# Retuned pacing of the attention filler work, a new PSUM split for the feed-forward stage, and a relocated gain precompute at start-up

A Trainium2 kernel in Tile, reviewed for correctness before it was run.

## The reference

~~~python
import math
import jax, jax.numpy as jnp
from jax import lax
import numpy as np
D_MODEL = 1024
BATCH = 1
SEQ = 1024
DEPTH = 1
D_MIX = D_MODEL
ML_HEADS = 4
ML_DH = 96
ML_W = ML_HEADS * ML_DH
ML_CHUNK = 64
ML_CONV = 4
SB_HEADS = 6
SB_DH = 64
SB_W = SB_HEADS * SB_DH
SB_BLOCK = 128
S5_GROUP_CH = 16
S5_W = D_MIX - ML_W - SB_W
S5_GROUPS = S5_W // S5_GROUP_CH
S5_STATE = 64
S5_DT_MIN = 1e-3
S5_DT_MAX = 1e-1
D_FF = 2816
FFN_CONV = 3
EPS = 1e-6
IN_WIDTHS = (2 * ML_W, ML_W, ML_W, 2 * ML_HEADS, SB_W, SB_W, SB_W, S5_W)
N_IN = 4 * ML_W + 2 * ML_HEADS + 3 * SB_W + S5_W
kernel_name = 'hymba_style_mlstm_stickbreak_s5_hybrid'
def rmsnorm(x, g):
    xf = x.astype(jnp.float32)
    y = xf * lax.rsqrt(jnp.mean(xf * xf, axis=-1, keepdims=True) + EPS)
    return (y * g.astype(jnp.float32)).astype(x.dtype)
def causal_dwconv(x, w):
    K, C = w.shape
    return lax.conv_general_dilated(
        x, w[:, None, :].astype(x.dtype), window_strides=(1,), padding=[(K - 1, 0)],
        dimension_numbers=('NWC', 'WIO', 'NWC'), feature_group_count=C)
def split_cols(z, widths):
    out, off = [], 0
    for w in widths:
        out.append(z[..., off:off + w])
        off += w
    return out
def mlstm(q, k, v, i_pre, f_pre):
    B, L, H, Dh = q.shape
    C = ML_CHUNK
    NC = L // C
    k = k * (Dh ** -0.5)
    qc = q.reshape(B, NC, C, H, Dh)
    kc = k.reshape(B, NC, C, H, Dh)
    vc = v.reshape(B, NC, C, H, Dh)
    ic = i_pre.reshape(B, NC, C, H)
    b = jnp.cumsum(jax.nn.log_sigmoid(f_pre).reshape(B, NC, C, H), axis=2)
    b_tot = b[:, :, -1]
    w_log = b_tot[:, :, None] - b + ic
    m_loc = jnp.max(w_log, axis=2)
    wexp = jnp.exp(w_log - m_loc[:, :, None])
    dC = jnp.einsum('bnchk,bnchv->bnhkv', wexp[..., None] * kc, vc)
    dn = jnp.einsum('bnch,bnchk->bnhk', wexp, kc)
    def step(carry, inp):
        Cs, ns, m = carry
        dC_j, dn_j, m_j, bt_j = inp
        m_new = jnp.maximum(bt_j + m, m_j)
        a = jnp.exp(bt_j + m - m_new)
        c = jnp.exp(m_j - m_new)
        Cn = a[..., None, None] * Cs + c[..., None, None] * dC_j
        nn = a[..., None] * ns + c[..., None] * dn_j
        return (Cn, nn, m_new), (Cs, ns, m)
    init = (jnp.zeros((B, H, Dh, Dh), jnp.float32), jnp.zeros((B, H, Dh), jnp.float32),
            jnp.zeros((B, H), jnp.float32))
    xs = (jnp.moveaxis(dC, 1, 0), jnp.moveaxis(dn, 1, 0), jnp.moveaxis(m_loc, 1, 0), jnp.moveaxis(b_tot, 1, 0))
    _, (C_prev, n_prev, m_prev) = lax.scan(step, init, xs)
    C_prev = jnp.moveaxis(C_prev, 0, 1)
    n_prev = jnp.moveaxis(n_prev, 0, 1)
    m_prev = jnp.moveaxis(m_prev, 0, 1)
    inter_log = b + m_prev[:, :, None]
    Dlog = b[:, :, :, None, :] - b[:, :, None, :, :] + ic[:, :, None, :, :]
    causal = jnp.tril(jnp.ones((C, C), dtype=bool))[None, None, :, :, None]
    Dlog = jnp.where(causal, Dlog, -jnp.inf)
    m_t = jnp.maximum(inter_log, jnp.max(Dlog, axis=3))
    s = jnp.einsum('bnthd,bnshd->bntsh', qc, kc) * jnp.exp(Dlog - m_t[:, :, :, None, :])
    inter_scale = jnp.exp(inter_log - m_t)
    num = (jnp.einsum('bntsh,bnshd->bnthd', s, vc)
           + inter_scale[..., None] * jnp.einsum('bnthk,bnhkv->bnthv', qc, C_prev))
    den = jnp.sum(s, axis=3) + inter_scale * jnp.einsum('bnthk,bnhk->bnth', qc, n_prev)
    h = num / jnp.maximum(jnp.abs(den), jnp.exp(-m_t))[..., None]
    return h.reshape(B, L, H, Dh)
def stick_breaking(q, k, v):
    B, L, H, Dh = q.shape
    scale = Dh ** -0.5
    outs = []
    for blk in range(L // SB_BLOCK):
        q0 = blk * SB_BLOCK
        kv_len = q0 + SB_BLOCK
        z = jnp.einsum('bthd,bshd->bhts', q[:, q0:kv_len], k[:, :kv_len]) * scale
        t_pos = q0 + jnp.arange(SB_BLOCK)
        s_pos = jnp.arange(kv_len)
        causal = s_pos[None, :] < t_pos[:, None]
        log_1mb = jnp.where(causal, jax.nn.log_sigmoid(-z), 0.0)
        suffix = lax.cumsum(log_1mb, axis=3, reverse=True) - log_1mb
        a = jnp.where(causal, jnp.exp(jax.nn.log_sigmoid(z) + suffix), 0.0)
        outs.append(jnp.einsum('bhts,bshd->bthd', a, v[:, :kv_len]))
    return jnp.concatenate(outs, axis=1)
def s5(u, a_re, a_im, log_dt, b_re, b_im, c_re, c_im, d, glu_w, glu_b):
    f32 = jnp.float32
    Bsz, L, _ = u.shape
    ug = u.reshape(Bsz, L, S5_GROUPS, S5_GROUP_CH)
    lam = lax.complex(jnp.minimum(a_re.astype(f32), -1e-4), a_im.astype(f32))
    dt = jnp.exp(log_dt.astype(f32))[:, None]
    lam_bar = jnp.exp(lam * dt)
    b_bar = ((lam_bar - 1.0) / lam)[..., None] * lax.complex(b_re.astype(f32), b_im.astype(f32))
    bu = jnp.einsum('gph,blgh->blgp', b_bar, ug.astype(jnp.complex64))
    a_full = jnp.broadcast_to(lam_bar, bu.shape)
    def combine(e1, e2):
        a1, b1 = e1
        a2, b2 = e2
        return a1 * a2, a2 * b1 + b2
    _, states = lax.associative_scan(combine, (a_full, bu), axis=1)
    y = jnp.einsum('ghp,blgp->blgh', lax.complex(c_re.astype(f32), c_im.astype(f32)), states).real
    y = y + d.astype(f32) * ug
    y = jax.nn.gelu(y.reshape(Bsz, L, S5_W))
    return y * jax.nn.sigmoid(y @ glu_w.astype(f32) + glu_b.astype(f32))
def setup_inputs(seed: int = 0) -> dict:
    key = jax.random.key(seed)
    ks = jax.random.split(key, 32)
    f32 = jnp.float32
    nrm = lambda k, shape: jax.random.normal(k, shape, f32)
    gain = lambda k, shape: 1.0 + 0.02 * nrm(k, shape)
    L_ = DEPTH
    f_bias = jnp.linspace(3.0, 6.0, ML_HEADS, dtype=f32)
    ml_gate_b = jnp.concatenate([0.1 * nrm(ks[5], (L_, ML_HEADS)),
                                 f_bias[None, :] + 0.1 * nrm(ks[6], (L_, ML_HEADS))], axis=-1)
    a_im0 = math.pi * jnp.arange(S5_STATE, dtype=f32)
    return {
        'x': nrm(ks[0], (BATCH, SEQ, D_MODEL)),
        'norm_mix_g': gain(ks[1], (L_, D_MODEL)),
        'w_in': nrm(ks[2], (L_, D_MODEL, N_IN)) * D_MODEL ** -0.5,
        'ml_conv_w': nrm(ks[3], (L_, ML_CONV, 2 * ML_W)) * ML_CONV ** -0.5,
        'ml_conv_b': 0.02 * nrm(ks[4], (L_, 2 * ML_W)),
        'ml_gate_b': ml_gate_b,
        'ml_out_g': gain(ks[7], (L_, ML_HEADS, ML_DH)),
        'sb_q_g': gain(ks[8], (L_, SB_DH)),
        'sb_k_g': gain(ks[9], (L_, SB_DH)),
        'sb_out_g': gain(ks[10], (L_, SB_HEADS, SB_DH)),
        's5_a_re': -0.5 + 0.01 * nrm(ks[11], (L_, S5_GROUPS, S5_STATE)),
        's5_a_im': a_im0 + 0.01 * nrm(ks[12], (L_, S5_GROUPS, S5_STATE)),
        's5_log_dt': jax.random.uniform(ks[13], (L_, S5_GROUPS), f32, math.log(S5_DT_MIN), math.log(S5_DT_MAX)),
        's5_b_re': nrm(ks[14], (L_, S5_GROUPS, S5_STATE, S5_GROUP_CH)) * (2 * S5_GROUP_CH) ** -0.5,
        's5_b_im': nrm(ks[15], (L_, S5_GROUPS, S5_STATE, S5_GROUP_CH)) * (2 * S5_GROUP_CH) ** -0.5,
        's5_c_re': nrm(ks[16], (L_, S5_GROUPS, S5_GROUP_CH, S5_STATE)) * (2 * S5_STATE) ** -0.5,
        's5_c_im': nrm(ks[17], (L_, S5_GROUPS, S5_GROUP_CH, S5_STATE)) * (2 * S5_STATE) ** -0.5,
        's5_d': nrm(ks[18], (L_, S5_GROUPS, S5_GROUP_CH)),
        's5_glu_w': nrm(ks[19], (L_, S5_W, S5_W)) * S5_W ** -0.5,
        's5_glu_b': 0.02 * nrm(ks[20], (L_, S5_W)),
        's5_out_g': gain(ks[21], (L_, S5_W)),
        'w_out': nrm(ks[22], (L_, D_MIX, D_MODEL)) * D_MIX ** -0.5,
        'norm_ffn_g': gain(ks[23], (L_, D_MODEL)),
        'ffn_w_up': nrm(ks[24], (L_, D_MODEL, 2 * D_FF)) * D_MODEL ** -0.5,
        'ffn_conv_w': nrm(ks[25], (L_, FFN_CONV, D_FF)) * FFN_CONV ** -0.5,
        'ffn_w_down': nrm(ks[26], (L_, D_FF, D_MODEL)) * D_FF ** -0.5,
    }
def reference(x, norm_mix_g, w_in, ml_conv_w, ml_conv_b, ml_gate_b, ml_out_g, sb_q_g, sb_k_g, sb_out_g,
              s5_a_re, s5_a_im, s5_log_dt, s5_b_re, s5_b_im, s5_c_re, s5_c_im, s5_d, s5_glu_w, s5_glu_b,
              s5_out_g, w_out, norm_ffn_g, ffn_w_up, ffn_conv_w, ffn_w_down):
    f32 = jnp.float32
    Bsz, L, _ = x.shape
    dtype = x.dtype
    for l in range(DEPTH):
        h = rmsnorm(x, norm_mix_g[l])
        z = h @ w_in[l]
        ml_qk, ml_v, ml_o, ml_if, sb_q, sb_k, sb_v, s5_u = split_cols(z, IN_WIDTHS)
        qk = jax.nn.silu(causal_dwconv(ml_qk, ml_conv_w[l]) + ml_conv_b[l])
        mq, mk = qk[..., :ML_W], qk[..., ML_W:]
        gates = (ml_if + ml_gate_b[l]).astype(f32)
        hm = mlstm(mq.reshape(Bsz, L, ML_HEADS, ML_DH).astype(f32),
                   mk.reshape(Bsz, L, ML_HEADS, ML_DH).astype(f32),
                   ml_v.reshape(Bsz, L, ML_HEADS, ML_DH).astype(f32),
                   gates[..., :ML_HEADS], gates[..., ML_HEADS:])
        hm = rmsnorm(hm, ml_out_g[l]).reshape(Bsz, L, ML_W) * jax.nn.sigmoid(ml_o.astype(f32))
        sq = rmsnorm(sb_q.reshape(Bsz, L, SB_HEADS, SB_DH).astype(f32), sb_q_g[l])
        sk = rmsnorm(sb_k.reshape(Bsz, L, SB_HEADS, SB_DH).astype(f32), sb_k_g[l])
        hs = stick_breaking(sq, sk, sb_v.reshape(Bsz, L, SB_HEADS, SB_DH).astype(f32))
        hs = rmsnorm(hs, sb_out_g[l]).reshape(Bsz, L, SB_W)
        h5 = s5(s5_u.astype(f32), s5_a_re[l], s5_a_im[l], s5_log_dt[l], s5_b_re[l], s5_b_im[l],
                s5_c_re[l], s5_c_im[l], s5_d[l], s5_glu_w[l], s5_glu_b[l])
        h5 = rmsnorm(h5, s5_out_g[l])
        mix = jnp.concatenate([hm, hs, h5], axis=-1).astype(dtype)
        x = x + mix @ w_out[l]
        h = rmsnorm(x, norm_ffn_g[l])
        up = h @ ffn_w_up[l]
        g, v = up[..., :D_FF], up[..., D_FF:]
        g = causal_dwconv(g, ffn_conv_w[l])
        x = x + (jax.nn.silu(g) * v) @ ffn_w_down[l]
    return x
_first_inputs = setup_inputs
def setup_inputs(seed=0):
    import zlib
    import numpy as np
    out = dict(_first_inputs(seed))
    spreads = {}
    factors = {'norm_mix_g': 2.875,
     'ml_conv_b': 8.0,
     'ml_out_g': 8.0,
     'sb_q_g': 8.0,
     'sb_k_g': 8.0,
     'sb_out_g': 5.699,
     's5_a_re': 8.0,
     's5_c_re': 2.685,
     's5_c_im': 2.699,
     's5_glu_b': 8.0,
     's5_out_g': 6.369,
     'norm_ffn_g': 4.755}
    for name, (base, spread) in spreads.items():
        noise = np.random.default_rng([zlib.crc32(name.encode()), seed]).standard_normal(out[name].shape)
        drawn = base * np.exp(spread * noise) if base else spread * noise
        out[name] = __import__('jax').numpy.asarray(drawn.astype(out[name].dtype))
    for name, factor in factors.items():
        out[name] = (out[name] * factor).astype(out[name].dtype)
    return out
_narrow_inputs = setup_inputs
def setup_inputs(seed=0):
    out = dict(_narrow_inputs(seed))
    wider = {'ml_conv_b': 3.59, 'ml_out_g': 4.33, 'sb_out_g': 3.84, 's5_a_re': 12.0, 's5_out_g': 3.92}
    for name, times in wider.items():
        mean = out[name].mean()
        out[name] = (mean + times * (out[name] - mean)).astype(out[name].dtype)
    return out
_drawn_inputs = setup_inputs
def setup_inputs(seed=0):
    import zlib
    import numpy as np
    out = dict(_drawn_inputs(seed))
    spreads = {}
    factors = {}
    for name, (base, spread) in spreads.items():
        noise = np.random.default_rng([zlib.crc32(name.encode()), seed]).standard_normal(out[name].shape)
        drawn = base * np.exp(spread * noise) if base else spread * noise
        out[name] = __import__('jax').numpy.asarray(drawn.astype(out[name].dtype))
    for name, factor in factors.items():
        out[name] = (out[name] * factor).astype(out[name].dtype)
    return out
~~~

## The kernel before

This version read memory that it had not written, or went out of bounds:

~~~text
RuntimeError: Attempt to read data for sbuf tensor prm_82 (id: 7) accessed memory that's uninitialized
~~~

Parts that the change does not touch are left out, as marked.

~~~python
from contextlib import ExitStack
import numpy as np
import concourse.bacc as bacc
import concourse.bass as bass
import concourse.tile as tile
from concourse import mybir
from concourse.bass_utils import run_bass_kernel_spmd
F32 = mybir.dt.float32
F32R = mybir.dt.float32r
BF16 = mybir.dt.bfloat16
I32 = mybir.dt.int32
AF = mybir.ActivationFunctionType
ALU = mybir.AluOpType
AX = mybir.AxisListType
PSUM = bass.MemoryType.PSUM
DRAM = bass.MemoryType.DRAM
P = 128
T = 1024
NT = T // P
D = 1024
KD = D // P
EPS = 1e-6
NEG = -1e30
MLH, MLD = 4, 96
SBH, SBD = 6, 64
S5G, S5H, S5P = 16, 16, 64
CH = 8
NCH = T // CH
FF = 2816
NF = FF // P
FG = 2
EARLY = 2
VO_FIRST, VO_EACH = 19.0, 3.4
GATE_AT = 6
FILL = (8,.6,.7,.5)
AHEAD, BEHIND = 3, 1
MIX_ORDER = (3, 4, 5, 6, 7, 0, 1, 2)
RELU_ACT = (1, 4, 7)
COPY_ACT = range(9)
O_QK, O_V, O_O, O_IF, O_SQ, O_SK, O_SV, O_U = 0, 768, 1152, 1536, 1544, 1928, 2312, 2696
PRM = {}
_n = 0
for _name, _w in (
    ("gmix", KD), ("gffn", KD), ("mlg", 3), ("sbg", 3), ("s5g", 2), ("glub", 2),
    ("convw", 24), ("convb", 6), ("gateb", 8), ("qg", 1), ("kg", 1), ("fconv", NF * 3),
):
    PRM[_name] = (_n, _n + _w)
    _n += _w
NPRM = _n
P5 = {}
_n = 0
for _name, _w in (
    ("are", 8), ("aim", 8), ("ldt", 8), ("bre", 128), ("bim", 128), ("cre", 128), ("cim", 128),
    ("dd", 128),
# ... lines 55 to 58 left out
CST = {}
# ... lines 60 to 65 left out
NCST = _n
# ... lines 67 to 69 left out
class Kernel:
# ... lines 71 to 74 left out
    def pool(self, name, bufs=1, side=None, space=None):
        st = ExitStack()
        self.open.append(st)
        kw = {} if space is None else {"space": space}
        p = st.enter_context(self.tc.tile_pool(name=name, bufs=bufs, side=side, **kw))
        return st, p
    def tt(self, out, a, b, op, eng=None):
        (eng or self.nc.vector).tensor_tensor(out=out, in0=a, in1=b, op=op)
    def mul(self, out, a, b, eng=None):
        self.tt(out, a, b, ALU.mult, eng)
    def add(self, out, a, b, eng=None):
        self.tt(out, a, b, ALU.add, eng)
    def sub(self, out, a, b, eng=None):
        self.tt(out, a, b, ALU.subtract, eng)
    def ts(self, out, a, s1, op0, s2=None, op1=None, eng=None):
        kw = {} if op1 is None else {"op1": op1}
        (eng or self.nc.vector).tensor_scalar(out=out, in0=a, scalar1=s1, scalar2=s2, op0=op0, **kw)
# ... lines 92 to 100 left out
    def rsqrt(self, y, ss, v, t, mean, eps):
        self.ts(v, ss, mean, ALU.mult, eps, ALU.add)
        self.act(t, v, AF.Ln)
        self.act(y, t, AF.Exp, scale=-0.5)
        self.stt(t, y, -0.5, y, ALU.mult, ALU.mult)
        self.mul(t, t, v)
        self.stt(y, t, 1.5, y, ALU.add, ALU.mult)
    def wunit(self, src, n, eng=None):
        with self.tc.high_priority():
            return self.wunit_(src, n, eng)
    def wunit_(self, src, n, eng, step=512):
        nc = self.nc
        raw = self.wp.tile([P, 512], F32, tag="wr", name="wr", bufs=3)
        hi = self.wp.tile([P, 512], F32R, tag="wh", name="wh", bufs=6)
        lo = self.wp.tile([P, 512], F32R, tag="wl", name="wl", bufs=6)
# ... lines 116 to 134 left out
    def tok_units(self, group, N, src, evict, per=2):
        for t in range(NT):
            ps = self.pj.tile([P, 512], F32, tag="pj", name="pj")
# ... lines 138 to 157 left out
    def feat_units(self, group, src, evict, ks=range(KD)):
        for m in range(2):
            for half in range(2):
                ps = self.pj.tile([P, 512], F32, tag="pj", name="pj")
# ... lines 162 to 170 left out
    def rstd_rows(self, S, col, R, tmp_pool, mean, dtag="rs_d"):
        nc = self.nc
        ps = self.tr.tile([P, 512], F32, tag="tr", name="tr")
        for t in range(NT):
            nc.tensor.matmul(out=ps[:, t:t + 1], lhsT=S[:, t * P:(t + 1) * P], rhs=self.ones[:, 0:1], start=True, stop=True)
        v = tmp_pool.tile([P, NT], F32, tag="rs_v", name="rs_v")
        t_ = tmp_pool.tile([P, NT], F32, tag="rs_t", name="rs_t")
        self.rsqrt(col, ps[:, :NT], v, t_, mean, EPS)
        dg = tmp_pool.tile([P, NT, P], F32, tag=dtag, name="rs_d")
        for t in range(NT):
            self.ts(dg[:, t, :], self.ident, col[:, t:t + 1], ALU.mult)
        for half in range(2):
            ps = self.tr.tile([P, 512], F32, tag="tr", name="tr")
            nc.tensor.matmul(out=ps, lhsT=self.ones, rhs=dg[:, half * 4:half * 4 + 4, :], start=True, stop=True)
            nc.scalar.copy(out=R[:, half * 512:half * 512 + 512], in_=ps)
    def run(self, upto="all"):
        nc, a = self.nc, self.a
        L, Rt = "left", "right"
        st_c, cp = self.pool("const", side=L)
        st_w, self.wp = self.pool("wst", side=L)
        st_h, hp = self.pool("hT", side=L)
        st_d, self.dram = self.pool("dram", space=DRAM)
        st_tr, self.tr = self.pool("tr", bufs=2, space=PSUM)
        st_pj, self.pj = self.pool("pj", bufs=2, space=PSUM)
        st_pz, self.pz = self.pool("pz", bufs=3, space=PSUM)
        st_pv, self.pv = self.pool("pv", bufs=1, space=PSUM)
        self.st_pj, self.st_pz, self.st_pv = st_pj, st_pz, st_pv
        st_k, keep = self.pool("keep", side=Rt)
        cst = cp.tile([P, NCST], F32, name="cst")
        prm = cp.tile([P, NPRM], F32, name="prm")
        self.prm = lambda n: prm[:, PRM[n][0]:PRM[n][1]]
        C = lambda n: cst[:, CST[n][0]:CST[n][1]]
        self.ident, self.flip, self.last, self.triu = C("ident"), C("flip"), C("last"), C("triu")
        self.delta = C("delta")
        self.ones = cp.tile([P, P], F32, name="ones")
        nc.vector.memset(self.ones, 1.0)
        self.identb = cp.tile([P, P], BF16, name="identb")
        self.sbmask = cp.tile([P, P], BF16, name="sbmask")
        self.mlmask = cp.tile([P, P], BF16, name="mlmask")
        self.R = cp.tile([P, T], F32, name="R")
        self.col = cp.tile([P, NT], F32, name="col")
        hT = [(hp.tile([P, T], F32R, name=f"hh{k}"), hp.tile([P, T], F32R, name=f"hl{k}")) for k in range(KD)]
        self.hT = hT
        self.h5 = [keep.tile([P, T], F32, name=f"h5{m}") for m in range(2)]
        self.sbv = sbv = [keep.tile([P, SBH * SBD], F32, name=f"sbv{j}") for j in range(NT)]
        self.gz = keep.tile([P, NT, 8], F32, name="gz")
        st_e, ep = self.pool("s5", side=Rt)
        p5 = ep.tile([P, NP5], F32, name="p5")
        st_x, xp = self.pool("xst", side=L)
        S2 = ep.tile([P, 2, T], F32, tag="AB", name="S2")
        S = [S2[:, i, :] for i in range(2)]
        ugroup = []
        gm = self.prm("gmix")
        self.act(self.col, self.ones[:, 0:NT], AF.Square)
        self.qg8 = cp.tile([P, 1], F32, name="qg8")
        self.ts(self.qg8, self.prm("qg"), SBD ** -0.5, ALU.mult)
        for k in range(KD):
            xk = xp.tile([P, T], F32, tag="xk", name="xk", bufs=KD)
            cuts = [slice(0, T)] if k else [slice(0, 512), slice(512, T)]
            for c in cuts:
                nc.sync.dma_start(out=xk[:, c], in_=a["xT"][k][:, c])
                if k == 0 and c.start == 0:
                    nc.sync.dma_start(out=prm, in_=a["prm"])
                    ugroup.append(self.wunit_(a["w_u"][0], 512, None, 256))
            if k and k % 2 == 0:
                ugroup.append(self.wunit_(a["w_u"][k // 2], 512, None))
            if k == 1:
                nc.sync.dma_start(out=p5, in_=a["p5"])
            if k == 5:
                nc.sync.dma_start(out=cst, in_=a["cst"])
            for c in cuts:
                self.act(hT[k][0][:, c], xk[:, c], AF.Copy, scale=gm[:, k:k + 1])
                self.stt(hT[k][1][:, c], xk[:, c], gm[:, k:k + 1], hT[k][0][:, c].bitcast(F32), ALU.mult, ALU.subtract)
            if k < 2:
                self.act(S[k], xk, AF.Square)
            else:
                sq = ep.tile([P, T], F32, tag=f"t{k % 2}", name="sq")
                self.act(sq, xk, AF.Square)
                self.add(S[k % 2], S[k % 2], sq, (nc.gpsimd, nc.vector)[k % 2])
        self.add(S[0], S[0], S[1])
        NV = SBH * SBD
        vgroup = []
        for k in range(KD):
            raw = self.wp.tile([P, 512], F32, tag="wr", name="wr", bufs=3)
            nc.sync.dma_start(out=raw[:, :NV + 8], in_=a["w_vg"][k])
            w = xp.tile([P, 2, 512], F32, tag="xk", name="wvg", bufs=KD)
            hi, lo = (w[:, i, :NV + 8].bitcast(F32R) for i in range(2))
            nc.vector.tensor_copy(out=hi, in_=raw[:, :NV + 8])
            self.sub(lo, raw[:, :NV + 8], hi.bitcast(F32))
            vgroup.append((hi, lo))
        nc.vector.tensor_copy(out=self.identb, in_=self.ident)
        nc.vector.tensor_copy(out=self.sbmask, in_=C("sbmask"))
        nc.vector.tensor_copy(out=self.mlmask, in_=C("mlmask"))
        s5 = self.s5_prep(ep, p5)
        ups = {}
        for m in range(2):
            for half in range(2):
                pool, tag = (self.pv, "pv") if (m, half) == (1, 1) else (self.pz, "pz")
                ups[m, half] = pool.tile([P, 512], F32, tag=tag, name="ups")
        for k in range(KD):
# ... lines 271 to 277 left out
        self.ud = self.dram.tile([2, P, T], F32, name="ud")
        for m in range(2):
            um = ep.tile([P, CH, NCH], F32, tag="DC"[m], name="um")
# ... lines 281 to 287 left out
        def put_v(t, ps):
            self.act(sbv[t], ps[:, :NV], AF.Copy, scale=self.col[:, t:t + 1])
            self.stt(self.gz[:, t, :], ps[:, NV:NV + 8], self.col[:, t:t + 1], self.prm("gateb"), ALU.mult, ALU.add)
        self.tok_major(vgroup, NV + 8, hT, put_v, 1)
        st_x.close()
# ... lines 293 to 297 left out
        self.vt = [vp.tile([P, MLH, MLD + 1], F32, name=f"vt{c}") for c in range(NT)]
# ... lines 299 to 310 left out
        self.sg = op.tile([P, NT, MLH * MLD], F32, name="sg")
# ... lines 312 to 352 left out
    def mix_parts(self, st_h):
# ... lines 354 to 356 left out
        self.mix = mix = [(mx.tile([P, T], F32R, name=f"mh{k}"), mx.tile([P, T], F32R, name=f"ml{k}")) for k in range(KD)]
        def turned(k):
            src = [self.sg[:, t, :] for t in range(NT)] if k < 3 else self.sbv
            gain = self.prm("mlg" if k < 3 else "sbg")[:, k % 3:k % 3 + 1]
            hi, lo = mix[k]
            for half in range(2):
                cols = slice(half * 512, half * 512 + 512)
                ps = self.tr.tile([P, 512], F32, tag="tr", name="tr")
                for q in range(4):
                    nc.tensor.transpose(out=ps[:, q * P:(q + 1) * P], in_=src[half * 4 + q][:, (k % 3) * P:(k % 3 + 1) * P], identity=self.ident)
                self.act(hi[:, cols], ps, AF.Copy, scale=gain)
                self.stt(lo[:, cols], ps, gain, hi[:, cols].bitcast(F32), ALU.mult, ALU.subtract)
        for k in (3, 4, 5):
            yield k
# ... lines 371 to 380 left out
    def mixed(self, st_r):
        nc, a = self.nc, self.a
        mix = self.mix
        for st in st_r:
            st.close()
        st_x2, xp = self.pool("x2", side="right")
        self.x2 = [xp.tile([P, T], F32, name=f"x2_{k}") for k in range(KD)]
        self.g2 = [(xp.tile([P, T], F32R, name=f"gh{k}"), xp.tile([P, T], F32R, name=f"gl{k}")) for k in range(KD)]
        st_y, yp = self.pool("x2t", side="right")
        S = yp.tile([P, T], F32, name="S2")
        gf = self.prm("gffn")
        for p in range(4):
            g = self.wgroup(a["w_out"][p])
            def evict(m, half, ps):
                n = 2 * p + m
                hs = slice(half * 512, half * 512 + 512)
                res = yp.tile([P, 512], F32, tag="res", name="res", bufs=3)
# ... lines 398 to 401 left out
                self.act(hi[:, hs], x2, AF.Copy, scale=gf[:, n:n + 1])
                self.stt(lo[:, hs], x2, gf[:, n:n + 1], hi[:, hs].bitcast(F32), ALU.mult, ALU.subtract)
                if n == 0:
                    self.act(S[:, hs], x2, AF.Square)
                else:
                    sq = yp.tile([P, 512], F32, tag="sq2", name="sq2", bufs=2)
# ... lines 408 to 413 left out
            for ks, n in ((MIX_ORDER[:5], 0), (MIX_ORDER[5:], 15)):
                for m in range(2):
                    for half in range(2):
                        if n == 0:
                            pool, tag = (self.pj, "pj") if m == 0 else (self.pz, "pz")
                            first[m, half] = pool.tile([P, 512], F32, tag=tag, name="first")
                        run(self.mm3_steps(first[m, half], self.feat_pairs(g, m, half, mix, ks), n, 24))
                        if n:
                            evict(m, half, first[m, half])
        for half in range(2):
            hs = slice(half * 512, half * 512 + 512)
            ps = self.tr.tile([P, 512], F32, tag="tr", name="tr")
            nc.tensor.matmul(out=ps, lhsT=self.ones, rhs=S[:, hs], start=True, stop=True)
            v, t_ = (yp.tile([P, 512], F32, tag=n, name=n) for n in ("rs_v", "rs_t"))
            self.rsqrt(self.R[:, hs], ps, v, t_, 1.0 / D, EPS)
        st_y.close()
        self.st_mx.close()
    def ffn(self):
        nc, a = self.nc, self.a
        for st in (self.st_pv, self.st_pz, self.st_pj):
            st.close()
        st_f, fp = self.pool("ffn", side="left")
        st_pf, pf = self.pool("pf", bufs=1, space=PSUM)
        st_pd, pd = self.pool("pd", bufs=2, space=PSUM)
        R = self.R
        cw = self.prm("fconv").rearrange("p (m i) -> p m i", i=3)
        gs = [fp.tile([P, T + 2], F32, name=f"gs{i}") for i in range(2)]
        for g_ in gs:
            nc.vector.memset(g_[:, 0:2], 0.0)
        def up(f):
            g = self.wgroup(a["w_up"][f])
            pad = gs[f % 2]
            tv = fp.tile([P, T], F32, tag="tv", name="tv", bufs=2)
            for m in range(2):
                for half in range(2):
                    hs = slice(half * 512, half * 512 + 512)
                    ps = pf.tile([P, 512], F32, tag=f"pf{m}{half}", name="pf")
                    self.mm3(ps, self.feat_pairs(g, m, half, self.g2))
                    dst = pad[:, 2 + half * 512:2 + half * 512 + 512] if m == 0 else tv[:, hs]
                    self.mul(dst, ps, R[:, hs])
            c = fp.tile([P, T], F32, tag="cv", name="cv", bufs=2)
            self.act(c, pad[:, 0:T], AF.Copy, scale=cw[:, f, 0:1])
            for i in range(1, 3):
                self.stt(c, pad[:, i:i + T], cw[:, f, i:i + 1], c, ALU.mult, ALU.add)
            self.act(c, c, AF.Silu)
            self.mul(tv, c, tv, nc.gpsimd)
            hi = fp.tile([P, T], F32R, tag="ah", name="ah", bufs=2 * FG)
            lo = fp.tile([P, T], F32R, tag="al", name="al", bufs=2 * FG)
# ... lines 462 to 464 left out
        def wdown(f):
            hi = fp.tile([P, D], F32R, tag="dh", name="dh", bufs=FG + 1)
            lo = fp.tile([P, D], F32R, tag="dl", name="dl", bufs=FG + 1)
            for half in range(2):
                hs = slice(half * 512, half * 512 + 512)
                raw = self.wp.tile([P, 512], F32, tag="wr", name="wr", bufs=3)
# ... lines 471 to 474 left out
        def part(n, cols, terms):
            w = cols.stop - cols.start
            ps = pd.tile([P, 512], F32, tag="pd", name="pd")[:, :w]
# ... lines 478 to 485 left out
        def down_last(acts, ws):
            terms = list(zip(acts, ws))
            for n in range(EARLY):
                for hs in halves:
                    part(n, hs, terms[:-1])
            for n in range(KD):
                end = n == KD - 1
                for cols in (halves[0], slice(512, 768), slice(768, 1024)) if end else halves:
                    part(n, cols, terms[-1:] if n < EARLY else terms)
                    if end:
                        nc.sync.dma_start(out=a["out"][n][:, cols], in_=self.x2[n][:, cols])
# ... lines 497 to 508 left out
    def ml_qk(self, qp, ps):
        nc = self.nc
        cw = self.prm("convw").rearrange("p (m i) -> p m i", m=6)
        cb = self.prm("convb")
        for p in ps:
            g = self.wgroup(self.a["w_qk"][p], self.nc.gpsimd)
            raws = {}
            def evict(m2, half, ps):
                m = 2 * p + m2
                if half == 0:
                    raws[m2] = qp.tile([P, T + 3], F32, tag="raw", name="raw", bufs=2)
# ... lines 520 to 524 left out
                acc = qp.tile([P, T], F32, tag="cacc", name="cacc")
                self.act(acc, raw[:, 0:T], AF.Identity, scale=cw[:, m, 0:1], bias=cb[:, m:m + 1])
                for i in range(1, 4):
                    self.stt(acc, raw[:, i:i + T], cw[:, m, i:i + 1], acc, ALU.mult, ALU.add)
                nc.sync.dma_start(out=self.qkd[m * P:(m + 1) * P, :], in_=acc)
            yield from self.feat_units(g, self.hT, evict)
    def ml_load(self, mp):
        self.qk = [mp.tile([MLD, T], F32, name=f"qk{h}") for h in range(8)]
# ... lines 533 to 535 left out
    def ml_gates(self, mp, gp):
        nc = self.nc
        sm = lambda n: mp.tile([P, NT, MLH], F32, name=n)
        flat = lambda ap: ap.rearrange("p c h -> p (c h)")
        fg, ig = self.gz[:, :, 4:8], self.gz[:, :, 0:4]
        lf, l, it = sm("lf"), sm("gl"), sm("it")
        self.stt(l, fg, -1.0, fg, ALU.mult, ALU.max)
        self.act(l, l, AF.Exp, scale=-1.0)
        self.act(l, l, AF.Ln, bias=1.0)
        self.ts(lf, fg, 0.0, ALU.min)
        self.sub(lf, lf, l)
        nc.vector.tensor_copy(out=it, in_=ig)
        b = sm("gb")
        ps = self.tr.tile([P, 512], F32, tag="tr", name="tr")
# ... lines 550 to 552 left out
        for n, src in (("lfr", lf), ("itr", it)):
            rows[n] = gp.tile([MLH, T], F32, name=n)
            for half in range(2):
                ps = self.tr.tile([P, 512], F32, tag="tr", name="tr")
# ... lines 557 to 559 left out
        mr = gp.tile([MLH, T], F32, name="mr")
        nc.vector.tensor_tensor_scan(out=mr, data0=rows["lfr"], data1=rows["itr"], initial=0.0, op0=ALU.add, op1=ALU.max)
        m = sm("gm")
        ps = self.tr.tile([P, 512], F32, tag="tr", name="tr")
# ... lines 564 to 567 left out
        ps = self.tr.tile([P, 512], F32, tag="tr", name="tr")
        nc.tensor.matmul(out=ps[:, 0:32], lhsT=self.last, rhs=flat(m), start=True, stop=True)
        nc.vector.tensor_copy(out=flat(ml), in_=ps[:, 0:32])
        ps = self.tr.tile([P, 512], F32, tag="tr", name="tr")
# ... lines 572 to 575 left out
        ab = gp.tile([P, NT, 100], F32, name="ab")
# ... lines 577 to 593 left out
        self.al = mp.tile([100, NT, P], F32R, name="al")
        self.bmr = mp.tile([100, NT, P], F32, name="bmr")
# ... lines 596 to 599 left out
        for half in range(2):
            ps = self.tr.tile([P, 512], F32, tag="tr", name="tr")
# ... lines 602 to 606 left out
        self.rb = [mp.tile([100, MLH, P], F32R, name=f"rb{i}") for i in range(2)]
# ... lines 608 to 632 left out
    def ml_chunks(self, mp):
        nc = self.nc
        W = MLD + 1
        Cst = None
        ld = MLH * MLD
        for c in range(NT):
# ... lines 639 to 646 left out
            pe = self.pz.tile([P, MLH, P], F32, tag="pz", name="pz")
            nc.tensor.matmul(out=pe, lhsT=self.al[:, c, :], rhs=rb, start=True, stop=False)
            nc.tensor.matmul(out=pe, lhsT=self.identb, rhs=self.mlmask.unsqueeze(1).broadcast_to([P, MLH, P]), start=False, stop=True)
            E = mp.tile([P, MLH, P], F32, tag="E", name="E", bufs=2)
            self.act(E, pe, AF.Exp)
            pss = self.pz.tile([P, MLH, P], F32, tag="pz", name="pz")
# ... lines 653 to 655 left out
            pn = self.pv.tile([P, 512], F32, tag="pv", name="pv")
# ... lines 657 to 660 left out
            nd = mp.tile([P, MLH, W], F32, tag="nd", name="nd", bufs=2)
            if c > 0:
                pi = self.pz.tile([P, 512], F32, tag="pz", name="pz")
# ... lines 664 to 670 left out
            sm = lambda n: mp.tile([P, MLH], F32, tag=n, name=n, bufs=2)
            dn, s2, fv, ft, fr = sm("dn"), sm("s2"), sm("mfv"), sm("mft"), sm("mfr")
            den = nd[:, :, MLD]
            self.stt(dn, den, -1.0, den, ALU.mult, ALU.max)
            self.tt(dn, dn, self.em[:, c, :], ALU.max)
            nc.vector.reciprocal(out=dn, in_=dn)
            h_ = mp.tile([P, MLH, MLD], F32, tag="h", name="h", bufs=2)
            self.mul(h_, nd[:, :, 0:MLD], dn.unsqueeze(2).broadcast_to([P, MLH, MLD]))
            sq = mp.tile([P, MLH, MLD], F32, tag="msq", name="msq", bufs=2)
# ... lines 680 to 687 left out
            pk = self.tr.tile([P, 512], F32, tag="tr", name="tr")
            for h in range(4):
                nc.tensor.transpose(out=pk[:, h * MLD:(h + 1) * MLD], in_=k[h], identity=self.ident[0:MLD, 0:MLD])
            kw = mp.tile([P, MLH, MLD], F32, tag="kw", name="kw", bufs=2)
            self.mul(kw, pk[:, 0:ld].rearrange("p (h d) -> p h d", h=MLH), self.ws[:, c, :].unsqueeze(2).broadcast_to([P, MLH, MLD]))
            pc = self.tr.tile([P, 512], F32, tag="tr", name="tr")
# ... lines 694 to 696 left out
            new = mp.tile([MLD, MLH, W], F32, tag="C", name="C", bufs=2)
            if Cst is None:
                nc.vector.tensor_copy(out=new, in_=pcv)
            else:
                for h in range(4):
                    self.stt(new[:, h, :], Cst[:, h, :], self.dec[0:MLD, c, h:h + 1], pcv[:, h, :], ALU.mult, ALU.add)
            Cst = new
            self.mul(*done)
            yield 1.0
    def sb_proj(self, p):
        nc, zp = self.nc, self.zp
        g = self.wgroup(self.a["w_sqk"][p], self.nc.gpsimd)
        zq = [zp.tile([P, 256], F32, tag=f"zq{t}", name=f"zq{t}", bufs=2) for t in range(NT)]
        ss = zp.tile([P, NT, 4], F32, tag="ss", name="ss")
        def evict(t, ps):
            self.act(zq[t], ps, AF.Copy, scale=self.col[:, t:t + 1])
            sq = zp.tile([P, 256], F32, tag="zsq", name="zsq", bufs=2)
# ... lines 714 to 716 left out
        fac = zp.tile([P, NT, 4], F32, tag="fac", name="fac", bufs=2)
        v_ = zp.tile([P, NT, 4], F32, tag="fv", name="fv")
        t_ = zp.tile([P, NT, 4], F32, tag="ft", name="ft")
        self.rsqrt(fac, ss, v_, t_, 1.0 / SBD, EPS)
        self.zq[p] = zq, fac
    def sb_prep(self, pair):
        nc, sp = self.nc, self.sp
        zq, fac = self.zq[pair]
        for t in range(NT):
            z = zq[t].rearrange("p (h d) -> p h d", h=4)
            self.mul(z, z, fac[:, t, :].unsqueeze(2).broadcast_to([P, 4, SBD]), nc.gpsimd)
        yield
        mk = lambda tag, pool: pool.tile([P, T], F32R, tag=tag, name=tag)
        QH, KH, KL = (mk(n, self.zp) for n in ("QH", "KH", "KL"))
        QL = mk("QL", sp if pair % 2 else self.zp)
        kg = self.prm("kg")
        ring, tag = (self.tr, "tr") if pair else (self.pz, "pz")
        for half in range(2):
            hs = slice(half * 512, half * 512 + 512)
            for c, hi, lo, g in ((0, QH, QL, self.qg8), (1, KH, KL, kg)):
                ps = ring.tile([P, 512], F32, tag=tag, name=tag)
# ... lines 738 to 741 left out
                self.act(hi[:, hs], ps, AF.Copy, scale=g)
                self.stt(lo[:, hs], ps, g, hi[:, hs].bitcast(F32), ALU.mult, ALU.subtract)
                yield
        for h in range(2):
# ... lines 746 to 751 left out
    def attend(self, qp):
        blocks = [(i, b) for i in range(NT - 1, -1, -1) for b in range(i + 1)]
        N = len(blocks) // 4
# ... lines 755 to 759 left out
        self.qkd = self.dram.tile([8 * MLD, T], F32, name="qkd")
        fill = fills()
        self.due = 0.0
        chunks, prep, ready = {}, iter(()), []
        self.spend(fill, FILL[0])
        for s in range(-AHEAD, SBH * N + BEHIND):
            if 0 <= s < SBH * N:
# ... lines 767 to 769 left out
                self.sb_turn(chunks[s])
                self.spend(fill, FILL[1])
                next(prep, None)
            if s + AHEAD < SBH * N:
                h, n = divmod(s + AHEAD, N)
                chunks[s + AHEAD] = self.sb_score(h, n, blocks[4 * n:4 * n + 4])
            self.spend(fill, FILL[2])
            if s >= BEHIND:
                ready.append(s - BEHIND)
            if s % N != BEHIND or s >= SBH * N:
                for x in ready:
                    self.sb_values(chunks.pop(x))
                ready = []
            self.spend(fill, FILL[3])
        run(fill)
    def sb_score(self, h, n, blocks):
# ... lines 786 to 793 left out
        z = self.pz.tile([P, 512], F32, tag="pz", name="pz")
# ... lines 795 to 803 left out
        mk = lambda tag: sp.tile([P, 512], F32, tag=tag, name=tag, bufs=3)
# ... lines 805 to 810 left out
        else:
            self.ts(rl, z, 0.0, ALU.max)
        for i, b, at, m in segs:
            s = slice(at * P, (at + m) * P)
# ... lines 815 to 821 left out
    def sb_turn(self, chunk):
        nc = self.nc
        h, n, segs, rl = chunk
        ps = self.tr.tile([P, 512], F32, tag="tr", name="tr")
        for q in range(4):
            nc.tensor.transpose(out=ps[:, q * P:(q + 1) * P], in_=rl[:, q * P:(q + 1) * P], identity=self.ident)
        aT = self.sp.tile([P, 512], F32, tag="saT", name="saT", bufs=3)
        (nc.scalar.copy if n in COPY_ACT else nc.vector.tensor_copy)(out=aT, in_=ps)
        chunk.append(aT)
    def sb_values(self, chunk):
        nc = self.nc
        h, n, segs, rl, aT = chunk
        if n == 0:
            self.sb_out = self.pv.tile([P, NT, SBD], F32, tag="pv", name="pv")
        out = self.sb_out
        for i, b, at, m in segs:
            for q in range(m):
                nc.tensor.matmul(out=out[:, i, :], lhsT=aT[:, (at + q) * P:(at + q + 1) * P], rhs=self.sbv[i - b - q][:, h * SBD:(h + 1) * SBD],
                                 start=b + q == 0, stop=b + q == i)
        if i == 0:
            with self.tc.high_priority():
                for i in range(NT):
                    (nc.vector.tensor_copy, nc.scalar.copy)[i % 2](out=self.sbv[i][:, h * SBD:(h + 1) * SBD], in_=out[:, i, :])
    def sb_norm(self, sp):
        nc = self.nc
        ss = sp.tile([P, NT, SBH], F32, name="hss")
        for t in range(NT):
            sq = sp.tile([P, SBH * SBD], F32, tag="hsq", name="hsq", bufs=2)
            self.mul(sq, self.sbv[t], self.sbv[t], nc.gpsimd)
            nc.vector.tensor_reduce(out=ss[:, t, :], in_=sq.rearrange("p (h d) -> p h d", h=SBH), axis=AX.X, op=ALU.add)
        fac, v_, t_ = (sp.tile([P, NT, SBH], F32, name=n) for n in ("hfac", "hfv", "hft"))
        self.rsqrt(fac, ss, v_, t_, 1.0 / SBD, EPS)
        for t in range(NT):
            zv = self.sbv[t].rearrange("p (h d) -> p h d", h=SBH)
            self.mul(zv, zv, fac[:, t, :].unsqueeze(2).broadcast_to([P, SBH, SBD]), nc.gpsimd)
    def exp_acc(self, ep, x, n, tag, want):
        nc = self.nc
        mk = lambda s, dt=F32: ep.tile([P, n], dt, tag=f"{tag}{s}", name=f"{tag}{s}")
        xc, nf, f, p, e, s, si = mk("x"), mk("n"), mk("f"), mk("p"), mk("e"), mk("s"), mk("i", I32)
        self.ts(xc, x, -87.0, ALU.max, 88.0, ALU.min)
        self.ts(nf, xc, 1.4426950408889634, ALU.mult, 12582912.0, ALU.add)
        self.ts(nf, nf, 12582912.0, ALU.subtract)
        self.stt(f, nf, -0.693359375, xc, ALU.mult, ALU.add)
        self.stt(f, nf, 2.12194440e-4, f, ALU.mult, ALU.add)
        self.ts(p, f, 1.0 / 5040, ALU.mult, 1.0 / 720, ALU.add)
        for c in (1.0 / 120, 1.0 / 24, 1.0 / 6, 0.5):
            self.mul(p, p, f)
            self.ts(p, p, c, ALU.add)
        self.mul(p, p, f)
        self.stt(e, p, 1.0, f, ALU.add, ALU.mult)
        self.ts(s, nf, 8388608.0, ALU.mult, 1065353216.0, ALU.add)
        nc.vector.tensor_copy(out=si, in_=s)
        two = si.bitcast(F32)
# ... lines 875 to 889 left out
    def s5_prep(self, ep, p5):
        nc, a = self.nc, self.a
        NP = 8
        gp = nc.gpsimd
        Q = lambda n: p5[:, P5[n][0]:P5[n][1]]
        Q3 = lambda n: Q(n).rearrange("p (q h) -> p q h", q=NP)
        sm = lambda n: ep.tile([P, NP], F32, name=n)
        big = lambda tag, n, shape=None: ep.tile(shape or [P, T], F32, tag=tag, name=n)
        ar = sm("ar")
        self.ts(ar, Q("are"), -1e-4, ALU.min)
        dt, _ = self.exp_acc(ep, Q("ldt"), NP, "ed", False)
        x = sm("xr")
# ... lines 902 to 905 left out
        kf = sm("kf")
        self.ts(kf, th, 0.15915494309189535, ALU.mult, 12582912.0, ALU.add)
        self.ts(kf, kf, 12582912.0, ALU.subtract)
        c1 = 6.28125
        c2 = float(np.float32(1.93500518798828125e-3))
        c3 = float(2 * np.pi - c1 - c2)
        for c in (c1, c2, c3):
            self.stt(th, kf, -c, th, ALU.mult, ALU.add)
        self.ts(th, th, -3.1415925, ALU.max, 3.1415925, ALU.min)
        sn, s2, cm1, cs = sm("sn"), sm("s2"), sm("cm1"), sm("cs")
        self.act(sn, th, AF.Sin)
        self.act(s2, th, AF.Sin, scale=0.5)
        self.stt(cm1, s2, -2.0, s2, ALU.mult, ALU.mult)
        self.ts(cs, cm1, 1.0, ALU.add)
        Pr, Pi = ep.tile([P, NP, 9], F32, name="Pr"), ep.tile([P, NP, 9], F32, name="Pi")
        t1, t2 = sm("q1"), sm("q2")
# ... lines 922 to 943 left out
        br, bi = ep.tile([P, NP, 16], F32, name="br"), ep.tile([P, NP, 16], F32, name="bi")
        u1, u2 = ep.tile([P, NP, 16], F32, tag="va", name="u1"), ep.tile([P, NP, 16], F32, tag="vb", name="u2")
# ... lines 946 to 951 left out
        def square(zr, zi):
            self.mul(t1, zr, zr)
            self.mul(t2, zi, zi)
            self.stt(zi, zr, 2.0, zi, ALU.mult, ALU.mult)
            self.sub(zr, t1, t2)
        shp = [P, NP, CH, 16]
# ... lines 958 to 961 left out
        Prr, Pir = ep.tile([P, NP, CH], F32, name="Prr"), ep.tile([P, NP, CH], F32, name="Pir")
# ... lines 963 to 979 left out
        ta = ep.tile([P, NP, NCH // 2], F32, tag="va", name="wta")
        tb = ep.tile([P, NP, NCH // 2], F32, tag="vb", name="wtb")
# ... lines 982 to 992 left out
    def s5_mats(self, ep, Wr, Wi, r8, Zr, Zi, Hr, Hi, br, bi, dd):
        nc = self.nc
        NP = 8
        gp = nc.gpsimd
        big = lambda tag, n, shape=None: ep.tile(shape or [P, T], F32, tag=tag, name=n)
        Mr, Mi = big("C", "Mr", [P, NP, P]), big("D", "Mi", [P, NP, P])
        for src, dst in ((Zr, Mr), (Zi, Mi)):
            for q4 in range(2):
                ps = self.tr.tile([P, 512], F32, tag="tr", name="tr")
# ... lines 1002 to 1004 left out
        Bd = ep.tile([P, NP, 2, 32], F32, name="Bd")
        nc.vector.memset(Bd, 0.0)
        for g2 in range(2):
            ps_, gs_ = slice(g2 * 64, g2 * 64 + 64), slice(g2 * 16, g2 * 16 + 16)
            nc.vector.tensor_copy(out=Bd[ps_, :, 0, gs_], in_=br[ps_])
            self.ts(Bd[ps_, :, 1, gs_], bi[ps_], -1.0, ALU.mult)
        Kp = big("t0", "Kp", [32, NP, P])
        for q4 in range(2):
            ps = self.tr.tile([P, 512], F32, tag="tr", name="tr")
# ... lines 1014 to 1019 left out
        Kg = ep.tile([P, S5G, P], F32, tag="kg", name="Kg")
# ... lines 1021 to 1026 left out
    def s5_main(self, ep, Wr, Wi, r8, Mr, Mi, Hr, Hi, Kg):
        nc, a = self.nc, self.a
        NP = 8
        gp = nc.gpsimd
        big = lambda tag, n, shape=None: ep.tile(shape or [P, T], F32, tag=tag, name=n)
        U = big("u", "U", [P, S5G, NCH])
# ... lines 1033 to 1036 left out
        for q4 in range(2):
            ps = {}
            for c, M_ in ((0, Mr), (1, Mi)):
                ps[c] = self.tr.tile([P, 512], F32, tag="tr", name="tr")
# ... lines 1041 to 1047 left out
            va = ep.tile([P, 4, NCH], F32, tag="va", name="va")
            vb = ep.tile([P, 4, NCH], F32, tag="vb", name="vb")
# ... lines 1050 to 1052 left out
            va = ep.tile([P, 4, NCH], F32, tag="va", name="va")
            vb = ep.tile([P, 4, NCH], F32, tag="vb", name="vb")
# ... lines 1055 to 1058 left out
        for q in range(NP):
            for v_, y_ in ((Vr, Yr), (Vi, Yi)):
                nc.vector.tensor_tensor_scan(out=y_[:, q, :], data0=r8[:, q:q + 1].broadcast_to([P, NCH]), data1=v_[:, q, :],
                                             initial=0.0, op0=ALU.mult, op1=ALU.add)
        Xr, Xi = big("t0", "Xr", [P, NP, NCH + 1]), big("t1", "Xi", [P, NP, NCH + 1])
        nc.vector.memset(Xr[:, :, 0:1], 0.0)
        nc.vector.memset(Xi[:, :, 0:1], 0.0)
        for q4 in range(2):
            qs = slice(q4 * 4, q4 * 4 + 4)
            xa = ep.tile([P, 4, NCH], F32, tag="va", name="xa")
            xb = ep.tile([P, 4, NCH], F32, tag="vb", name="xb")
# ... lines 1070 to 1072 left out
            xa = ep.tile([P, 4, NCH], F32, tag="va", name="xa")
            xb = ep.tile([P, 4, NCH], F32, tag="vb", name="xb")
            self.mul(xa, Yr[:, qs], Wi[:, qs])
            self.mul(xb, Yi[:, qs], Wr[:, qs], gp)
            self.stt(Xi[:, qs, 1:], xa, -1.0, xb, ALU.mult, ALU.subtract)
        yd = self.dram.tile([2, P, T], F32, name="yd")
        yg = big("AB", "yg", [P, S5G, NCH])
        for m in range(2):
            for g2 in range(2):
                ps = self.tr.tile([P, 512], F32, tag="tr", name="tr")
# ... lines 1083 to 1096 left out
    def s5_tail(self, tp, yd):
        nc = self.nc
        gw = self.wp.tile([P, 2, 256], F32, tag="wr", name="wr", bufs=3)
# ... lines 1100 to 1103 left out
        sg = tp.tile([P, 2, T], F32, name="sg5")
        for half in range(2):
            hs = slice(half * 512, half * 512 + 512)
            for m in range(2):
                ps = self.tr.tile([P, 512], F32, tag="tr", name="tr")
                for k in range(2):
                    nc.tensor.matmul(out=ps, lhsT=gw[:, k, m * P:(m + 1) * P], rhs=y[k][:, hs], start=k == 0, stop=k == 1)
                self.act(sg[:, m, hs], ps, AF.Identity, bias=self.prm("glub")[:, m:m + 1])
        yield
        self.act(sg, sg, AF.Sigmoid)
# ... lines 1114 to 1117 left out
        for half in range(2):
            hs = slice(half * 512, half * 512 + 512)
            ps = self.tr.tile([P, 512], F32, tag="tr", name="tr")
# ... lines 1121 to 1125 left out
        for m in range(2):
            self.stt(y[m], y[m], self.prm("s5g")[:, m:m + 1], self.R, ALU.mult, ALU.mult)
TABLE_SET = {AF.Exp: 6, AF.Ln: 6, AF.Sin: 9, AF.Gelu_apprx_tanh: 11, AF.Sigmoid: 2, AF.Silu: 18}
def place_tables(nc):
# ... lines 1130 to 1165 left out
def host(inputs):
# ... lines 1167 to 1171 left out
    o["w_u"] = _pack(w, _r(O_U, 256))
    o["w_vg"] = np.ascontiguousarray(w[:, _r(O_SV, SBH * SBD) + _r(O_IF, 8)].reshape(KD, P, SBH * SBD + 8))
    o["w_sqk"] = np.stack([_pack(w, _r(O_SQ + 128 * p, 128) + _r(O_SK + 128 * p, 128)) for p in range(3)])
    o["w_qk"] = np.stack([_pack(w, _r(O_QK + 256 * p, 256)) for p in range(3)])
# ... lines 1176 to 1178 left out
    o["w_dn"] = np.ascontiguousarray(x["ffn_w_down"][0].reshape(NF, P, 2, 512).transpose(0, 2, 1, 3))
    prm = np.zeros((P, NPRM), f)
    def put(n, v):
        v = np.asarray(v, f).reshape(v.shape[0], -1)
        prm[:v.shape[0], PRM[n][0]:PRM[n][1]] = v
    cols = lambda v, n: v.reshape(n, P).T
    put("gmix", cols(x["norm_mix_g"][0], KD))
# ... lines 1186 to 1192 left out
    put("gateb", np.broadcast_to(x["ml_gate_b"][0], (P, 8)))
    put("qg", np.concatenate([x["sb_q_g"][0]] * 2)[:, None])
    put("kg", np.concatenate([x["sb_k_g"][0]] * 2)[:, None])
    put("fconv", x["ffn_conv_w"][0].T.reshape(NF, P, 3).transpose(1, 0, 2))
    o["prm"] = prm
    p5 = np.zeros((P, NP5), f)
    def put5(n, v):
        p5[:v.shape[0], P5[n][0]:P5[n][1]] = v.reshape(v.shape[0], -1)
    st = lambda v: v.reshape((8, P) + v.shape[2:]).swapaxes(0, 1)
    put5("are", st(x["s5_a_re"][0]))
    put5("aim", st(x["s5_a_im"][0]))
    put5("ldt", st(np.broadcast_to(x["s5_log_dt"][0][:, None], (S5G, S5P))))
    put5("bre", st(x["s5_b_re"][0]))
    put5("bim", st(x["s5_b_im"][0]))
    put5("cre", st(x["s5_c_re"][0].transpose(0, 2, 1)))
    put5("cim", st(x["s5_c_im"][0].transpose(0, 2, 1)))
    dd = np.zeros((2, 16, 8, 16), f)
    for g in range(S5G):
# ... lines 1211 to 1217 left out
def build(tc, aps, tap=None, upto="all"):
    with ExitStack() as ctx:
        k = Kernel(ctx, tc, aps, tap)
        k.run(upto)
        for st in reversed(k.open):
            st.close()
def kernel(**inputs):
    arrays = host(inputs)
    nc = bacc.Bacc("TRN2", target_bir_lowering=False, num_devices=1, dynamic_dma_scratch_size=1024)
    aps = {n: nc.dram_tensor(n, v.shape, F32, kind="ExternalInput").ap() for n, v in arrays.items()}
    aps["out"] = nc.dram_tensor("out", (KD, P, T), F32, kind="ExternalOutput").ap()
# ... lines 1229 to 1234 left out
~~~

## The change

The scaled query gain `qg8` is now computed after the input loop, where the parameter table has already been loaded. The feed-forward stage releases all four earlier PSUM pools, the transpose ring included, and divides the eight banks into four for the down projection and four for the up projection. With the larger down-projection ring, five output tiles instead of two begin their last accumulation before the final activation is ready. The `FILL` constants are rebalanced so that projection work is spread a little differently over the attention steps.

~~~diff
--- before.py
+++ after.py
@@ -28,12 +28,12 @@
 NCH = T // CH
 FF = 2816
 NF = FF // P
 FG = 2
-EARLY = 2
+EARLY = 5
 VO_FIRST, VO_EACH = 19.0, 3.4
 GATE_AT = 6
-FILL = (8,.6,.7,.5)
+FILL = (6, .7, .7, .4)
 AHEAD, BEHIND = 3, 1
 MIX_ORDER = (3, 4, 5, 6, 7, 0, 1, 2)
 RELU_ACT = (1, 4, 7)
 COPY_ACT = range(9)
@@ -193,9 +193,9 @@
         st_tr, self.tr = self.pool("tr", bufs=2, space=PSUM)
         st_pj, self.pj = self.pool("pj", bufs=2, space=PSUM)
         st_pz, self.pz = self.pool("pz", bufs=3, space=PSUM)
         st_pv, self.pv = self.pool("pv", bufs=1, space=PSUM)
-        self.st_pj, self.st_pz, self.st_pv = st_pj, st_pz, st_pv
+        self.st_psum = st_pv, st_pz, st_pj, st_tr
         st_k, keep = self.pool("keep", side=Rt)
         cst = cp.tile([P, NCST], F32, name="cst")
         prm = cp.tile([P, NPRM], F32, name="prm")
         self.prm = lambda n: prm[:, PRM[n][0]:PRM[n][1]]
@@ -222,9 +222,8 @@
         ugroup = []
         gm = self.prm("gmix")
         self.act(self.col, self.ones[:, 0:NT], AF.Square)
         self.qg8 = cp.tile([P, 1], F32, name="qg8")
-        self.ts(self.qg8, self.prm("qg"), SBD ** -0.5, ALU.mult)
         for k in range(KD):
             xk = xp.tile([P, T], F32, tag="xk", name="xk", bufs=KD)
             cuts = [slice(0, T)] if k else [slice(0, 512), slice(512, T)]
             for c in cuts:
@@ -247,8 +246,9 @@
                 sq = ep.tile([P, T], F32, tag=f"t{k % 2}", name="sq")
                 self.act(sq, xk, AF.Square)
                 self.add(S[k % 2], S[k % 2], sq, (nc.gpsimd, nc.vector)[k % 2])
         self.add(S[0], S[0], S[1])
+        self.ts(self.qg8, self.prm("qg"), SBD ** -0.5, ALU.mult)
         NV = SBH * SBD
         vgroup = []
         for k in range(KD):
             raw = self.wp.tile([P, 512], F32, tag="wr", name="wr", bufs=3)
@@ -429,13 +429,13 @@
         st_y.close()
         self.st_mx.close()
     def ffn(self):
         nc, a = self.nc, self.a
-        for st in (self.st_pv, self.st_pz, self.st_pj):
+        for st in self.st_psum:
             st.close()
         st_f, fp = self.pool("ffn", side="left")
+        st_pd, pd = self.pool("pd", bufs=4, space=PSUM)
         st_pf, pf = self.pool("pf", bufs=1, space=PSUM)
-        st_pd, pd = self.pool("pd", bufs=2, space=PSUM)
         R = self.R
         cw = self.prm("fconv").rearrange("p (m i) -> p m i", i=3)
         gs = [fp.tile([P, T + 2], F32, name=f"gs{i}") for i in range(2)]
         for g_ in gs:
~~~

## The check

The check is the build for the chip, then a run in the instruction-level simulator with its race detector on. The run must end, and the outputs must be finite and agree with the reference within bounds. The ways it can end:

A. it passes
B. a data race: two accesses to the same memory (SBUF, PSUM or DRAM) that nothing orders, a PSUM bank conflict among them
C. a semaphore race: a wait that different increments can meet, or an increment or clear that is not ordered with a wait and can change what the wait sees
D. deadlock or hang: instructions wait on each other for ever, whether the build finds the cycle, the simulator stops, or the run times out
E. NaN or inf turns up in an output or on the way
F. wrong values: finite, but they differ from the reference by more than the check allows
G. a read of memory that was never written or still holds another tile's data, or an access out of bounds
H. the build refuses the kernel: no space, an operand or instruction that the hardware rules do not allow, or a check of the builder such as low-precision accumulation
I. the chip stops the program with an error

## The review, before the run

**Start-up reads.** The earlier failure was `qg8` reading `prm` before any DMA into it had been traced. The read `self.ts(self.qg8, self.prm("qg"), ...)` now follows the k loop. `nc.sync.dma_start(out=prm, in_=a["prm"])` is traced in that loop at k = 0, on the first cut. The DMA covers the whole tile, so Tile has a write to order the read after.

The other early `prm` reader is `gm[:, k:k + 1]`. It is used only in the second `for c in cuts`, after that DMA. `cst` arrives at k = 5 and is first read at `identb`, after the loop. `p5` arrives at k = 1 and is first read in `s5_prep`. The first ACT instruction reads `ones`, which is memset earlier. `qg8` itself is consumed only in `sb_prep`, far later. No second read of this kind is visible.

**PSUM space.** The Trainium skill's PSUM page gives eight 2 KiB banks per partition.
- Before the feed-forward stage: tr 2 + pj 2 + pz 3 + pv 1 = 8.
- After it: `pd` with bufs=4 is 4 banks, and `pf` with tags pf00, pf01, pf10, pf11 at bufs=1 is 4 banks, so 8 in total.

Leaving `tr` open would have made ten, and it is now in the closing list. `self.st_psum = st_pv, st_pz, st_pj, st_tr` is the exact reverse of opening, so the stack order holds. The later `for st in reversed(k.open)` closes empty ExitStacks again, which does nothing.

**Use of `tr` after closing.** Its last visible user is the `R` computation at the end of `mixed`, before `ffn`. The visible parts of `up`, `wdown`, `part` and `down_last` take only `pf` and `pd`. The first `pd` and `pf` tiles inherit banks from closed pools. Tile waits for the old tiles' readers before the new first write, so this is neither a race nor a stale read.

**EARLY = 5.** The first loop calls `part(n, hs, terms[:-1])` for n = 0..4, which is 10 parts. The second loop uses `terms[-1:] if n < EARLY else terms`. Each (n, column) therefore receives every term exactly once. The split tail has n = 7 ≥ 5, so its 256-column pieces carry all terms.

Each `part` takes a fresh `pd` tile, so no accumulation group stays open between the two loops. At most four parts are in flight, and each frees its bank on eviction without needing a later part. There is no slot cycle. Regrouping the fp32 sums is negligible.

**FILL.** N = 36 // 4 = 9, so s runs from −3 to 54, which is 58 trips, 54 of them with `FILL[1]`.
- Total before: 8 + 54·0.6 + 58·1.2 = 110.
- Total after: 6 + 54·0.7 + 58·1.1 = 107.6.

`run(fill)` drains the remainder, so no work is lost. At the start of any step s ≥ 0 the new schedule is 2.3 units behind the old one.

The order that matters is `self.zq[p] = zq, fac` in `sb_proj` before `zq, fac = self.zq[pair]` in `sb_prep`. Too little fill would raise a KeyError while the kernel is traced. Pair 1 must be prepared before step s = 15 scores chunk 18. If its prep starts at s = 9, the fill spent by then is 6 + 12·1.1 + 9·0.7 = 25.5, against 27.8 before. If a unit is about a microsecond of matmul, one projection is about 20, which leaves room. The fill order and the prep trigger are in lines not shown, so this place deserves the least trust.

**Rings under the new pacing.** The zq tiles have two buffers, and pair 2 reuses the slots of pair 0, whose preparation should already be traced. `pj` serves the fills in order, `pz` serves scores, and `pv` serves `sb_out`. Only their interleaving moves, and Tile derives the waits again.

**Layouts and numerics.** No shape, dtype or formula changes apart from the regrouped sum. `sb_values` fills one bank group by group, i descending, each group finished before the next `start`, so clearing the written bits is harmless.

Chances: A 0.86, B 0.01, C 0.01, D 0.03, E 0.01, F 0.02, G 0.02, H 0.04, I 0.00.

Forecast: A

## The result

The version passed the check.

## Why

**The parameter table.** The version before stopped on a read of `prm_82` that was uninitialized. In it, `self.ts(self.qg8, self.prm("qg"), SBD ** -0.5, ALU.mult)` stood ahead of the `for k in range(KD)` loop. The only visible write, `nc.sync.dma_start(out=prm, in_=a["prm"])`, stands inside that loop at k = 0, first cut.

Tile derives waits from the order of the code, so a read placed ahead of every write has nothing to wait for. The new version puts the same line after `self.add(S[0], S[0], S[1])`. The DMA now precedes it and fills the whole tile. The two runs together settle this cause, because no other changed line reads `prm`.

`gm = self.prm("gmix")` still comes before the loop, but it only names a slice. Its first use as an operand is in the second `for c in cuts`, after the DMA at k = 0. Placing the `qg8` line inside the loop ahead of the `prm` DMA would have brought the fault back (not run).

**PSUM banks.** Before `ffn`, the pools take 2 + 2 + 3 + 1 = 8 banks. In `ffn`, `pd` takes 4 and the four `pf` tags take 4, which fills the eight banks that the Trainium skill's PSUM page gives.

This works because `self.st_psum = st_pv, st_pz, st_pj, st_tr` includes the transpose ring. With `tr` left open the demand would be ten banks, and the build should refuse it (not run). Closing `tr` is safe because its last visible reader is `self.rsqrt(self.R[:, hs], ps, v, t_, 1.0 / D, EPS)` at the end of `mixed`. Tile orders the first write of a new tile after the old tile's accesses.

**Five early outputs.** The first loop of `down_last` runs 5 × 2 = 10 parts with `terms[:-1]`. The second gives `terms[-1:]` to n = 0 to 4 and all of `terms` to n = 5 to 7. Each column range thus gets each term once.

The visible line `ps = pd.tile([P, 512], F32, tag="pd", name="pd")[:, :w]` takes a fresh tile per part, so a later part does not have to continue an earlier accumulation. Had the two loops used different bounds, some outputs would have lost or doubled terms and the values would have been wrong (not run). How a part is added into `x2` is in lines left out; the pass shows that the sum is right within the bounds.

**Pacing.** The opening spend and the 58 trips come to 6 + 54·0.7 + 58·1.1 = 107.6 units in place of 110. At the start of any step s ≥ 0 the new schedule is 2.3 units behind the old. `run(fill)` drains what remains.

The hazard is `zq, fac = self.zq[pair]` executing before `self.zq[p] = zq, fac` while the kernel is traced, which would stop the build with an error (a KeyError if `self.zq` is a dict, whose creation is not shown). The pass shows that this does not happen with these constants.

**Not settled.** The margin is unknown, since the body of `fills` and the trigger of `prep` are left out. The runs do not separate the effects of the new `EARLY`, `FILL` and PSUM split, and no timing is shown.

## On a chip

Nothing shown ran on a chip. The kernel handles activation tables through `TABLE_SET` and `place_tables`, and the Trainium skill's ScalarE page says that a function missing from the active set gives wrong, smooth-looking results without a fault; whether the simulator would notice that is not shown.

## The review in hindsight

The forecast was right. The deciding step was to place the moved `qg8` read against the `prm` DMA at k = 0, first cut, and then to look for any other early reader of `prm`, `cst` and `p5`. That closed the known failure instead of taking the move on trust. The bank count, 4 + 4 after all four pools close, and the term count over both loops of `down_last` closed the two new structural risks with numbers.

One step was weaker. "If a unit is about a microsecond of matmul, one projection is about 20" rests on a size of the unit that no line shown gives, so the conclusion that this "leaves room" was an estimate. The review did name the fill pacing as the place deserving the least trust, and the lines that would decide it are left out. The exact part of that passage, a constant lag of 2.3 units, holds.

## What to carry to other kernels

When a setup computation moves, or a load is moved behind it, find the first traced write of each tile it reads: dependency tracking that follows code order cannot make a read wait for a write that comes later. When PSUM pools are resized, add up the banks of every pool still open, and find the last user of each pool that is closed. When a split accumulation changes its bound, count the terms that each output receives over all loops that share the bound.
